# A change to a kernel

A Trainium2 kernel in raw Bass. Each change is traced through the code before it is run; then its result is given, and at the end why.

## The inputs

From the reference program:

~~~python
D_MODEL = 1024
BATCH = 1
SEQ = 512
DEPTH = 2
HEAD_DIM = 64
N_DIFF = 4
DIFF_V = 2 * HEAD_DIM
N_FOX = 8
N_SB = 8
N_BRANCH = 3
D_FF = 2816
Q_BLOCK = 128
EPS = 1e-6
SUBLN_EPS = 1e-5
A_QK = N_DIFF * 2 * HEAD_DIM
W_A = N_DIFF * DIFF_V
W_B = N_FOX * HEAD_DIM
W_C = N_SB * HEAD_DIM
IN_SIZES = (A_QK, A_QK, W_A, W_B, W_B, W_B, N_FOX, W_C, W_C, W_C, N_BRANCH * D_MODEL)
N_IN = 9 * 512 + N_FOX + N_BRANCH * D_MODEL
kernel_name = "hybrid_diff_fox_stickbreak_macaron"
_drawn_inputs = setup_inputs
def setup_inputs(seed: int = 0) -> dict:
    key = jax.random.key(seed)
    ks = jax.random.split(key, 24)
    f32 = jnp.float32
    def nrm(k, shape, fan_in):
        return jax.random.normal(k, shape, f32) * fan_in ** -0.5
    def gain(k, shape):
        return 1.0 + 0.05 * jax.random.normal(k, shape, f32)
    return {
        "x": jax.random.normal(ks[0], (BATCH, SEQ, D_MODEL), f32),
        "ffn1_norm": gain(ks[1], (DEPTH, D_MODEL)),
        "ffn1_w1": nrm(ks[2], (DEPTH, D_MODEL, D_FF), D_MODEL),
        "ffn1_w3": nrm(ks[3], (DEPTH, D_MODEL, D_FF), D_MODEL),
        "ffn1_w2": nrm(ks[4], (DEPTH, D_FF, D_MODEL), D_FF),
        "mix_norm": gain(ks[5], (DEPTH, D_MODEL)),
        "w_in": nrm(ks[6], (DEPTH, D_MODEL, N_IN), D_MODEL),
        "forget_bias": jax.random.uniform(ks[7], (DEPTH, N_FOX), f32, 1.0, 4.0),
        "diff_lq1": 0.1 * jax.random.normal(ks[8], (DEPTH, HEAD_DIM), f32),
        "diff_lk1": 0.1 * jax.random.normal(ks[9], (DEPTH, HEAD_DIM), f32),
        "diff_lq2": 0.1 * jax.random.normal(ks[10], (DEPTH, HEAD_DIM), f32),
        "diff_lk2": 0.1 * jax.random.normal(ks[11], (DEPTH, HEAD_DIM), f32),
        "diff_subln": gain(ks[12], (DEPTH, DIFF_V)),
        "proj_a": nrm(ks[13], (DEPTH, W_A, D_MODEL), W_A),
        "proj_b": nrm(ks[14], (DEPTH, W_B, D_MODEL), W_B),
        "proj_c": nrm(ks[15], (DEPTH, W_C, D_MODEL), W_C),
        "w_out": nrm(ks[16], (DEPTH, D_MODEL, D_MODEL), D_MODEL),
        "ffn2_norm": gain(ks[17], (DEPTH, D_MODEL)),
        "ffn2_w1": nrm(ks[18], (DEPTH, D_MODEL, D_FF), D_MODEL),
        "ffn2_w3": nrm(ks[19], (DEPTH, D_MODEL, D_FF), D_MODEL),
        "ffn2_w2": nrm(ks[20], (DEPTH, D_FF, D_MODEL), D_FF),
        "final_norm": gain(ks[21], (D_MODEL,)),
    }
def setup_inputs(seed=0):
    import zlib
    import numpy as np
    out = dict(_drawn_inputs(seed))
    spreads = {}
    factors = {'diff_lq1': 3.531, 'diff_lk2': 3.203}
    for name, (base, spread) in spreads.items():
        noise = np.random.default_rng([zlib.crc32(name.encode()), seed]).standard_normal(out[name].shape)
        drawn = base * np.exp(spread * noise) if base else spread * noise
        out[name] = __import__('jax').numpy.asarray(drawn.astype(out[name].dtype))
    for name, factor in factors.items():
        out[name] = (out[name] * factor).astype(out[name].dtype)
    return out
~~~

## The kernel

This version passes the check below. Parts that the changes do not touch are left out, as marked.

~~~python
from contextlib import ExitStack, contextmanager
import math
import numpy as np
import concourse.bass as bass
from concourse import mybir
F32 = mybir.dt.float32
F32R = mybir.dt.float32r
BF16 = mybir.dt.bfloat16
F16 = mybir.dt.float16
ACT = mybir.ActivationFunctionType
ALU = mybir.AluOpType
AX_X = mybir.AxisListType.X
P = 128
D_MODEL, SEQ, DEPTH, D_FF = 1024, 512, 2, 2816
# ... lines 15 to 17 left out
ND = D_MODEL // P
NF = D_FF // P
NQ = SEQ // P
NT = 4
# ... lines 22 to 24 left out
UNIT = 8
SLOTS = 3
QK_TILES = 18
# ... lines 28 to 32 left out
LAYER_UNITS = 2 * (FFN_A_UNITS + W2_UNITS * ND) + HEAD_UNITS * NT + TAIL_UNITS * ND // 2 + OUT_UNITS
N_UNITS = DEPTH * LAYER_UNITS
assert LAYER_UNITS % SLOTS == 0 and FFN_A_UNITS % SLOTS == 0 and OUT_UNITS % SLOTS == 0
Q_OFF = [P * i * (i + 1) // 2 for i in range(NQ)]
K_OFF = [P * (j * NQ - j * (j - 1) // 2) for j in range(NQ)]
TRI = P * NQ * (NQ + 1) // 2
PT_OFF = K_OFF[:-1] + [K_OFF[-1] + P]
PT_SIZE = TRI + P
# ... lines 41 to 43 left out
GAINS = 3 * DEPTH + 1
P_GAIN = 0
P_SUBLN = P_GAIN + GAINS * ND
P_FB = P_SUBLN + DEPTH
P_WF = P_FB + DEPTH
P_END = P_WF + DEPTH * ND * N_FOX
# ... lines 50 to 59 left out
class Counts:
    def __init__(self, eng, sems):
        self.eng = eng
        self.reg, self.more, self.base = {}, {}, {}
        for s in sems:
            self.reg[s] = eng.alloc_register(f"count_{len(self.reg)}_{eng.engine}".replace(".", "_"))
            eng.reg_mov(self.reg[s], 0)
            self.more[s], self.base[s] = 0, 0
    def value(self, sem, ahead=0):
        if self.base[sem] is None:
            self.base[sem] = self.eng.snap(self.reg[sem])
        return self.base[sem] + (self.more[sem] + ahead)
    def skip(self, sem, n=1):
        self.more[sem] += n
    def next(self, sem, n=1):
        self.more[sem] += n
        return self.value(sem)
    def peek(self, sem, n=1):
        return self.value(sem, n)
    def fold(self):
        for s, n in self.more.items():
            if n:
                self.eng.reg_add(self.reg[s], self.reg[s], n)
            self.more[s] = 0
            self.base[s] = None
    def read(self):
        for s in self.reg:
            self.base[s] = self.eng.snap(self.reg[s])
    @contextmanager
    def turns(self, first, last):
        self.fold()
        with self.eng.Fori(first, last) as i:
            self.read()
            yield i
            self.fold()
        self.read()
def trunk(nc, x, stream, params, lambdas, const, const_r, const_b, out):
    ctx = ExitStack()
    with ctx:
        def sb(name, cols, dt=F32):
            return ctx.enter_context(nc.sbuf_tensor(name, [P, cols], dt))
        O_HI, O_LO = 0, 3 * NT * SEQ
        QK = 2 * O_LO
        PT_HI = QK + QK_TILES * SEQ
        PT_LO = PT_HI + PT_SIZE
        AREA = PT_LO + PT_SIZE
# ... lines 106 to 114 left out
        area = sb("area", AREA, F32R)
# ... lines 116 to 129 left out
        def g_hi(f):
            return area[:, f * 2 * SEQ:f * 2 * SEQ + SEQ]
        def g_lo(f):
            return area[:, f * 2 * SEQ + SEQ:(f + 1) * 2 * SEQ]
        def half(hd):
            return slice(hd * HEAD, (hd + 1) * HEAD)
        def qk_tile(n):
            return area[:, QK + n * SEQ:QK + (n + 1) * SEQ]
# ... lines 138 to 141 left out
        def q_rest(branch, hd):
            return qk_tile(16 + hd if branch == 2 else branch * 8 + 4 + hd)
        def k_bias(branch, hd):
            return qk_tile(branch * 8 + 6 + hd)
        run_rounded = q_rest(0, 0)
        def val(branch, part):
            at = V_AT[branch] + part * (V_AT[branch + 1] - V_AT[branch]) // 2
            return v_area[:, at:at + (V_AT[branch + 1] - V_AT[branch]) // 2]
        def val_block(branch, head, part, j):
            at = j * P if branch == 0 else j * 3 * HEAD + head * HEAD
            return val(branch, part)[:, at:at + P]
        def tile(k):
            return scratch[:, k * SEQ:(k + 1) * SEQ]
        def first_square(d):
            return (tile(4), tile(6), bias_l[:], rstd[:])[d % 4]
        prob = [scratch[:, 2 * SEQ:2 * SEQ + TRI], scratch[:, 2 * SEQ + TRI:2 * SEQ + 2 * TRI]]
        acc = tile(7)
        ps = ctx.enter_context(nc.psum_tensor("ps", [P, 8, SEQ], F32))
        AUX, OB, SB0 = 2, 3, 4
        def slot(w, k, b=0):
            return w[:, (k * UNIT + b) * P:(k * UNIT + b + 1) * P]
        def stick_bank(j):
            spare = P if j == NQ - 1 else 0
            return ps[:, SB0 + j, spare:spare + (NQ - j) * P]
        def sem(name):
            return ctx.enter_context(nc.semaphore(name))
        x_landed = [sem(f"x_landed{k}") for k in range(2)]
        small_landed = sem("small_landed")
        const_set = sem("const_set")
        landed = [sem(f"landed{k}") for k in range(SLOTS)]
        w_hi_set = sem("w_hi_set")
        w_set = sem("w_set")
        unit_done = sem("unit_done")
# ... lines 175 to 180 stand in the diff
        u_hi_set = sem("u_hi_set")
        u_set = sem("u_set")
        ms_set = sem("ms_set")
        rstd_set = sem("rstd_set")
        gate_in = sem("gate_in")
        gate_out = sem("gate_out")
        up_set = sem("up_set")
        hid_set = sem("hid_set")
        g_hi_set = sem("g_hi_set")
        g_set = sem("g_set")
        lam_in = sem("lam_in")
        lam_out = sem("lam_out")
        wf_hi_set = sem("wf_hi_set")
        wf_set = sem("wf_set")
        forget_mm = sem("forget_mm")
        forget_in = sem("forget_in")
        forget_out = sem("forget_out")
        staged = sem("staged")
        qk_hi_set = sem("qk_hi_set")
# ... lines 200 to 222 left out
        tail_read = sem("tail_read")
        m_mid = sem("m_mid")
        m_hi_set = sem("m_hi_set")
        m_set = sem("m_set")
# ... lines 227 to 230 left out
        def _(sp):
            half = ND * SEQ // 2
            sp.dma_start(par[:], params).then_inc(x_landed[0], 16)
            sp.dma_start(cst[:], const).then_inc(x_landed[0], 16)
            sp.dma_start(h[:, 0:half], x[:, 0:half]).then_inc(x_landed[0], 16)
            counts = Counts(sp, [w_set])
            def load(unit, k):
                sp.dma_start(w_raw[:, k * UNIT * P:(k + 1) * UNIT * P], stream[unit, :, :]).then_inc(landed[k], 16)
            load(0, 0)
            sp.dma_start(h[:, half:], x[:, half:]).then_inc(x_landed[1], 16)
            load(1, 1)
            load(2, 2)
            sp.dma_start(scratch[:, 0:ROUNDED * P], const_r).then_inc(small_landed, 16)
            sp.dma_start(scratch[:, 1024:1024 + 2 * SEQ], const_b).then_inc(small_landed, 16)
            sp.dma_start(scratch[:, 5 * SEQ:6 * SEQ], lambdas).then_inc(small_landed, 16)
            with counts.turns(0, N_UNITS // SLOTS) as i:
                for k in range(SLOTS):
                    sp.wait_ge(w_set, counts.next(w_set))
                    sp.dma_start(w_raw[:, k * UNIT * P:(k + 1) * UNIT * P],
                                 stream[bass.ds(i * SLOTS + SLOTS + k, 1), :, :].rearrange("a p n -> p (a n)")
                                 ).then_inc(landed[k], 16)
            for d in range(ND):
                sp.wait_ge(y_set, d + 1)
                sp.dma_start(out[:, d * SEQ:(d + 1) * SEQ], tile(d)).then_inc(stored, 16)
            sp.wait_ge(stored, 16 * ND)
            for k in range(SLOTS):
                sp.wait_ge(landed[k], 16 * (N_UNITS // SLOTS + 1))
# ... lines 258 to 268 stand in the diff
                return pe.matmul(dst, lo, x_hi, start=False, stop=stop, **kw)
            def u(k):
                return u_hi[:, k * SEQ:(k + 1) * SEQ], u_lo[:, k * SEQ:(k + 1) * SEQ]
            def u_unit(bank, k, part=(0, UNIT), first=False):
                if part[0] == 0:
                    pe.wait_ge(w_set, c.next(w_set))
                for b in range(*part):
                    if first:
                        pe.wait_ge(u_set, c.next(u_set))
                    last = three(ps[:, bank, :], slot(w_hi, k, b), slot(w_lo, k, b), *u(b),
                                 start=b == 0, stop=b == UNIT - 1)
                return last
            def sum_of_squares():
                pe.wait_ge(acc_set, c.next(acc_set, ND))
                pe.matmul(ps[:, 7, :], ones, acc, start=True, stop=True).then_inc(ms_set, 1)
            def ffn():
                pe.wait_ge(up_set, c.next(up_set))
                u_unit(0, 0, first=True).then_inc(unit_done, 1)
                sum_of_squares()
                u_unit(1, 1).then_inc(unit_done, 2)
                c.skip(w_set)
                with c.turns(0, NF // 3) as _i:
# ... lines 291 to 296 left out
                with c.turns(0, ND // 2) as _i:
                    for d in range(2):
                        pe.wait_ge(h_set, c.next(h_set))
                        for k in range(W2_UNITS):
                            pe.wait_ge(w_set, c.next(w_set))
                            for b in range(min(UNIT, NF - k * UNIT)):
# ... lines 303 to 307 left out
                                last = three(ps[:, 6 + d, :], slot(w_hi, k, b), slot(w_lo, k, b),
                                             g_hi(f), g_lo(f), start=f == 0, stop=f == NF - 1)
                            last.then_inc(unit_done, 1)
                c.skip(g_set, NF)
            def forget():
                pe.wait_ge(const_set, 2)
                pe.wait_ge(wf_set, c.next(wf_set))
                for k in range(ND):
                    at = PT_HI + k * P
                    last = three(ps[:, AUX, :], area[:, at:at + P], area[:, at + ND * P:at + ND * P + P], *u(k),
                                 start=k == 0, stop=k == ND - 1)
                last.then_inc(forget_mm, 1)
                pe.wait_ge(rstd_set, c.next(rstd_set))
            def scores(branch, hd):
                for i in range(NQ):
                    pe.matmul(ps[:, SB0 + i, i * P:(i + 1) * P], ident_b, causal_b, start=True, stop=True)
                for i in range(NQ):
# ... lines 325 to 328 left out
                    pe.matmul(dst, q_rest(branch, hd)[:, m], k_bias(branch, hd)[:, 0:n], start=False, stop=True,
                              skip_group_check=True).then_inc(score_set, 1)
            def turn_probs(buf):
                for i in range(NQ):
                    pe.wait_ge(prob_set, c.next(prob_set))
                    for j in range(i + 1):
                        at = Q_OFF[i] + j * P
                        last = pe.transpose(ps[:, SB0 + j, (i - j) * P:(i - j + 1) * P], prob[buf][:, at:at + P], ident)
                last.then_inc(probs_turned, 1)
            def turn_values(st):
                for j in range(NQ):
                    last = pe.transpose(ps[:, AUX, j * P:(j + 1) * P], tile(st)[:, j * P:(j + 1) * P], ident)
                last.then_inc(turned, 1)
            def wide_keys(j):
                n = max(WIDE, (NQ - j) * P)
                end = PT_OFF[j] + (NQ - j) * P
                return n, area[:, PT_HI + end - n:PT_HI + end], area[:, PT_LO + end - n:PT_LO + end]
            def weighted(branch, head, first, final):
# ... lines 347 to 349 left out
                for j in range(NQ):
# ... lines 351 to 353 left out
                    last = three(ps[:, OB, SEQ - n:SEQ], v_hi, v_lo, w_hi_j, w_lo_j,
                                 start=first and j == 0, stop=final and j == NQ - 1)
                if final:
                    last.then_inc(o_mm, 1)
            def stick_scores(hd):
# ... lines 359 to 361 left out
                for j in range(NQ):
# ... lines 363 to 366 left out
                    pe.matmul(dst, k[:, m], q_rest(2, hd)[:, SEQ - n:], start=False, stop=True,
                              skip_group_check=True).then_inc(score_set, 1)
            def stick_sums():
                for i in range(NQ):
                    pe.wait_ge(pt_set, c.next(pt_set))
                    n, *parts = wide_keys(i)
                    for j in range(i + 1):
                        width = max(WIDE, (NQ - j) * P)
                        for part in parts:
                            last = pe.matmul(ps[:, SB0 + j, width - n:width], negtri_r if i == j else negones_r,
                                             part, start=False, stop=i == NQ - 1, skip_group_check=True)
                        if i == NQ - 1:
                            last.then_inc(stick_set, 1)
            def diff_norm(bank=AUX):
                pe.wait_ge(o_sq, c.next(o_sq))
                pe.matmul(ps[:, bank, :], ones, tile(7), start=True, stop=True).then_inc(o_ms, 1)
            def unit(k, first_block=0, end=UNIT, first=False):
                last = u_unit(k % 2, k % SLOTS, (first_block, end), first)
                if end == UNIT:
                    last.then_inc(unit_done, 1)
            def rest_of_tile(unit):
# ... lines 388 to 396 stand in the diff
                pe.wait_ge(qk_set, c.next(qk_set, 2))
                scores(0, 0)
                unit(1, 2, 7)
                pe.wait_ge(exp_set, c.next(exp_set, NQ))
                scores(0, 1)
                c.skip(exp_set, NQ)
                unit(1, 7)
            def heads(before):
                if before:
                    rest_of_tile(unit)
                    pe.wait_ge(staged, c.next(staged))
                    unit(2)
                    turn_probs(0)
                else:
                    unit(0, first=True)
                    sum_of_squares()
                    forget()
                    unit(1)
                    pe.wait_ge(staged, c.next(staged))
                    unit(2)
                pe.wait_ge(staged, c.next(staged))
                unit(3, 0, 3)
                if before:
                    weighted(0, 0, True, True)
                unit(3, 3, 5)
# ... lines 422 to 427 stand in the diff
                unit(4, 0, 6)
                if before:
                    pe.wait_ge(o_rstd, c.next(o_rstd))
                turn_values(0)
                stick_sums()
                unit(4, 6)
                pe.wait_ge(staged, c.next(staged))
                unit(5, 0, 3)
                weighted(2, 0, True, False)
                stick_scores(1)
                unit(5, 3)
                pe.wait_ge(staged, c.next(staged))
                unit(6, 0, 7)
                stick_sums()
                unit(6, 7)
                pe.wait_ge(staged, c.next(staged))
                unit(7, 0, 4)
                weighted(2, 1, False, True)
                pe.wait_ge(rows_set, c.next(rows_set))
                pe.wait_ge(qk_set, c.next(qk_set, 2))
                scores(1, 0)
                turn_values(1)
                unit(7, 4)
                pe.wait_ge(staged, c.next(staged))
                unit(8, 0, 2)
                turn_probs(0)
                unit(8, 2)
                weighted(1, 0, True, False)
                pe.wait_ge(rows_set, c.next(rows_set))
                scores(1, 1)
# ... lines 458 to 464 stand in the diff
                    if end == UNIT:
                        last.then_inc(unit_done, 1)
                rest_of_tile(gate)
                pe.wait_ge(v_set, c.peek(v_set))
                gate(2, 0, 5)
                turn_probs(0)
                gate(2, 5, 7)
                weighted(0, 0, True, True)
                gate(2, 7)
                diff_norm(SB0)
                c.skip(o_rstd)
                tail()
            def branch_products(k0, b0, banks, waits):
                for n, branch in enumerate(TAIL_ORDER):
                    if branch == 0:
                        pe.wait_ge(o_set, c.peek(o_set))
                    pe.wait_ge(tail_read, c.peek(tail_read, waits[n]))
                    for k in range(NT):
                        b = b0 + n * NT + k
# ... lines 484 to 486 left out
                        at = (branch * NT + k) * SEQ
                        last = three(ps[:, banks[n], :], slot(w_hi, s, b), slot(w_lo, s, b),
                                     area[:, O_HI + at:O_HI + at + SEQ], area[:, O_LO + at:O_LO + at + SEQ],
                                     start=k == 0, stop=k == NT - 1)
                        if b == UNIT - 1 or k == NT - 1:
                            last.then_inc(unit_done if b == UNIT - 1 else proj_mm, 1)
            def tail():
# ... lines 494 to 496 left out
                def gates(before):
                    for k in range(3):
                        pe.wait_ge(tail_read, c.peek(tail_read, before + k))
                        u_unit(k, k).then_inc(unit_done, 1)
                with c.turns(0, ND // 2 - 1) as _i:
# ... lines 502 to 504 left out
                    c.skip(tail_read, 12)
                products()
                gates(10)
                c.skip(tail_read, 12)
                def out_blocks(d, blocks):
                    for b in blocks:
                        if d == 0:
                            pe.wait_ge(m_set, c.next(m_set))
                        last = three(ps[:, 6 + d % 2, :], slot(w_hi, d % SLOTS, b), slot(w_lo, d % SLOTS, b),
                                     area[:, M_HI + b * SEQ:M_HI + (b + 1) * SEQ],
                                     area[:, M_LO + b * SEQ:M_LO + (b + 1) * SEQ], start=b == 0, stop=b == UNIT - 1)
                    return last
                for d in range(2):
                    pe.wait_ge(h_set, c.next(h_set))
                    pe.wait_ge(tail_read, c.peek(tail_read, (2, 7)[d]))
# ... lines 520 to 527 left out
                c.skip(w_set)
            with c.turns(0, DEPTH) as _l:
# ... lines 530 to 536 left out
        wf_bank = area[:, PT_HI:PT_HI + 2 * ND * P]
# ... lines 538 to 546 left out
        def keys(part, j):
            return area[:, part + PT_OFF[j]:part + PT_OFF[j] + (NQ - j) * P]
# ... lines 549 to 554 left out
        def half_val(branch, hd, part):
            at = 2 * hd * HEAD
            return val(branch, part).rearrange("p (j e) -> p j e", j=NQ)[:, :, at:at + HEAD]
        @block.scalar
        def _(act):
            c = Counts(act, [*landed, unit_done, act_done, h_set, ms_set, gate_in, hid_set, forget_in,
                             staged, turned, score_set, max_set, probs_turned, sp_set, stick_set, o_mm, o_ms,
                             o_norm, tail_read, m_mid])
            def hi(dst, src):
                return act.activation(dst, src, ACT.Copy)
            def split(k, after=True):
# ... lines 566 to 568 left out
                hi(w_hi[:, k * UNIT * P:(k + 1) * UNIT * P], w_raw[:, k * UNIT * P:(k + 1) * UNIT * P]
# ... lines 570 to 584 left out
            def hidden(at, k0, k1):
# ... lines 586 to 590 left out
                hi(area[:, bass.ds(at, SEQ)], tile(3)).then_inc(g_hi_set, 1)
            def ffn(gain):
# ... lines 593 to 596 left out
                with c.turns(0, NF // 3) as i:
                    for f in range(3):
                        hidden(i * (6 * SEQ) + (f + 1) * (2 * SEQ), 2 * f % SLOTS, (2 * f + 1) % SLOTS)
                with c.turns(0, ND // 2) as i:
                    for d in range(2):
                        for k in range(W2_UNITS):
                            split(k)
                        follow((i * 2 + d) * SEQ, gain + (i * 2 + d))
            def forget(layer):
                for k in range(ND):
                    dst = wf_bank[:, k * P:(k + 1) * P].rearrange("p (r n) -> p r n", n=N_FOX)
                    last = hi(dst, wf_source(layer, k))
                last.then_inc(wf_hi_set, 1)
                norm()
                split_qk(2, 0, 0)
                act.wait_ge(forget_in, c.next(forget_in))
                act.activation(tile(2), tile(3), ACT.Abs).then_inc(act_done, 1)
                act.wait_ge(act_done, c.next(act_done))
                act.activation(tile(2), tile(2), ACT.Exp, scale=-1.0).then_inc(act_done, 1)
                act.wait_ge(act_done, c.next(act_done))
# ... lines 617 to 622 stand in the diff
            def qk_hi(branch, which, k):
                act.wait_ge(staged, c.next(staged))
                for hd in range(2):
                    src = tile(k % 2)[half(hd), :]
                    if which == 0:
                        hi(q_twice(branch, hd)[half(1 - hd), :], src)
                        last = hi(q_twice(branch, hd)[half(hd), :], src)
                    else:
                        last = hi(k_both(branch, hd)[half(hd), :], src)
                        if branch != 2:
                            last = hi(k_bias(branch, hd)[half(hd), :], src)
                last.then_inc(qk_hi_set, 1)
            def exps(buf):
                for i in range(NQ):
                    act.wait_ge(max_set, c.next(max_set))
                    act.activation(query_block(buf, i), ps[:, SB0 + i, 0:(i + 1) * P], ACT.Exp,
                                   bias=neg_max(buf, i), accum_out=total(buf, i)).then_inc(exp_set, 1)
            def turned_hi():
                act.wait_ge(probs_turned, c.next(probs_turned))
                for j in range(NQ):
                    hi(keys(PT_HI, j), ps[:, SB0 + j, 0:(NQ - j) * P]).then_inc(pt_hi_set, 1)
# ... lines 644 to 656 left out
            def softplus_hi():
                for j in range(NQ):
                    act.wait_ge(sp_set, c.next(sp_set))
                    hi(keys(PT_HI, j), key_block(1, j)).then_inc(pt_hi_set, 1)
            def stick_weights():
# ... lines 662 to 664 left out
                for j in range(NQ):
                    act.wait_ge(act_done, c.next(act_done))
                    hi(keys(PT_HI, j), key_block(0, j)).then_inc(pt_hi_set, 1)
            def values_hi(branch):
                act.wait_ge(turned, c.next(turned))
                if branch == 0:
                    hi(val(0, 0), ps[:, AUX, :]).then_inc(v_hi_set, 1)
                else:
                    for hd in range(2):
                        hi(half_val(branch, hd, 0), half_tile(hd)).then_inc(v_hi_set, 1)
            def output_hi(branch, t):
                at = (t + branch * NT) * SEQ + O_HI
                if branch == 0:
                    act.wait_ge(o_norm, c.next(o_norm))
                    hi(area[:, bass.ds(at, SEQ)], tile(7)).then_inc(o_hi_set, 1)
                else:
                    act.wait_ge(o_mm, c.next(o_mm))
                    hi(area[:, bass.ds(at, SEQ)], ps[:, OB, :]).then_inc(o_hi_set, 1)
# ... lines 683 to 688 left out
                               scale=1.0 / (2 * HEAD)).then_inc(act_done, 1)
                act.wait_ge(act_done, c.next(act_done))
                act.activation(tile(7), tile(7), ACT.Exp, scale=-0.5).then_inc(o_rstd, 1)
            def rest_of_tile(t, project):
                values_hi(0)
                turned_hi()
                split(0)
                c.skip(score_set, NQ)
                exps(0)
                output_hi(1, t - 1)
                c.skip(score_set, NQ)
                exps(1)
                split(1)
                if project:
                    qk_hi(2, 0, 0)
                turned_hi()
            def heads(t, before):
                if before:
                    rest_of_tile(t, project=True)
# ... lines 708 to 713 stand in the diff
                split(2)
                if before:
                    output_rstd()
                stick_logs()
                softplus_hi()
                if before:
                    output_hi(0, t - 1)
                split(0)
                values_hi(2)
                stick_weights()
                split(1)
                qk_hi(1, 0, 3)
                stick_logs()
                softplus_hi()
                qk_hi(1, 2, 4)
                c.skip(staged)
                split(2)
                stick_weights()
                split(0)
                c.skip(score_set, NQ)
                exps(0)
                output_hi(2, t)
                values_hi(1)
                split(1)
                turned_hi()
                qk_hi(0, 0, 6)
                qk_hi(0, 2, 7)
                c.skip(staged)
                split(2)
                c.skip(score_set, NQ)
                exps(1)
# ... lines 745 to 751 stand in the diff
                split(2)
                output_rstd(SB0)
                output_hi(0, NT - 1)
                def gates(splits=True):
                    for k in range(3):
                        if splits:
                            split(k)
                        act.wait_ge(tail_read, c.next(tail_read))
                        act.activation(tile(1 + k), tile(6 * (k % 2)), ACT.Sigmoid).then_inc(gate_out, 1)
                def mixed_hi(at):
                    c.skip(tail_read, 3)
                    act.wait_ge(m_mid, c.next(m_mid))
                    hi(area[:, bass.ds(at, SEQ)], tile(4)).then_inc(m_hi_set, 1)
                def pair(at):
                    split(0)
                    mixed_hi(at + M_HI)
                    split(1)
                    split(2)
                    gates()
# ... lines 771 to 773 left out
                with c.turns(0, ND // 2 - 1) as i:
# ... lines 775 to 781 left out
            c.skip(h_set, 2)
            c.skip(tail_read, 9)
# ... lines 784 to 795 left out
            hi(cst_b[:], scratch[:, 0:IN_BF16 * P])
            hi(cst_r[:], scratch[:, IN_BF16 * P:ROUNDED * P]).then_inc(const_set, 1)
# ... lines 798 to 800 left out
            with c.turns(0, DEPTH) as layer:
# ... lines 802 to 806 left out
        def _(dve):
            c = Counts(dve, [w_hi_set, unit_done, vec_done, h_set, sq_set, acc_set, u_hi_set, rstd_set, gate_out,
                             gate_in, up_set, g_hi_set, wf_hi_set, forget_mm, forget_in, forget_out, qk_hi_set,
                             v_hi_set, score_set, exp_set, log_set, pt_hi_set, o_rstd, o_norm, o_hi_set,
                             proj_mm, tail_read, m_mid, m_hi_set, prob_set, qk_set])
# ... lines 812 to 817 left out
            def u_part(at, gain):
                dve.wait_ge(u_hi_set, c.next(u_hi_set))
                dve.scalar_tensor_tensor(u_lo[:, bass.ds(at, SEQ)], h[:, bass.ds(at, SEQ)], times(gain),
                                         u_hi[:, bass.ds(at, SEQ)].bitcast(F32), ALU.mult, ALU.subtract
                                         ).then_inc(u_set, 1)
            def add_square(square):
                dve.wait_ge(sq_set, c.next(sq_set))
                dve.tensor_tensor(acc, acc, square, ALU.add).then_inc(acc_set, 1)
                dve.wait_ge(acc_set, c.next(acc_set))
            def update(at, bank, factor, gain):
                dve.scalar_tensor_tensor(h[:, bass.ds(at, SEQ)], ps[:, bank, :], factor,
                                         h[:, bass.ds(at, SEQ)], ALU.mult, ALU.add).then_inc(h_set, 1)
# ... lines 830 to 832 left out
            def hidden(at, pair, k0, k1):
                a, b, e, v = tile(0), tile(1), tile(2), tile(3)
                dve.wait_ge(unit_done, c.next(unit_done))
                dve.tensor_tensor(a, ps[:, 2 * pair, :], rstd[:], ALU.mult).then_inc(gate_in, 1)
                c.skip(gate_in)
                split(k0)
                dve.wait_ge(unit_done, c.next(unit_done))
                dve.tensor_tensor(b, ps[:, 2 * pair + 1, :], rstd[:], ALU.mult).then_inc(up_set, 1)
                dve.wait_ge(up_set, c.next(up_set))
                dve.wait_ge(gate_out, c.next(gate_out))
                dve.tensor_tensor(v, e, b, ALU.mult).then_inc(hid_set, 1)
                split(k1)
                dve.wait_ge(g_hi_set, c.next(g_hi_set))
                lo(area[:, bass.ds(at + SEQ, SEQ)], v, area[:, bass.ds(at, SEQ)]).then_inc(g_set, 1)
            def ffn(gain):
# ... lines 848 to 851 left out
                with c.turns(0, NF // 3) as i:
                    for f in range(3):
                        hidden(i * (6 * SEQ) + (f + 1) * (2 * SEQ), (f + 1) % 3, 2 * f % SLOTS, (2 * f + 1) % SLOTS)
                dve.memset(acc, 0.0).then_inc(vec_done, 1)
                dve.wait_ge(vec_done, c.next(vec_done))
                with c.turns(0, ND // 2) as i:
                    for d in range(2):
                        for k in range(W2_UNITS - 1):
                            dve.wait_ge(unit_done, c.next(unit_done))
                            split(k)
                        dve.wait_ge(unit_done, c.next(unit_done))
                        update((i * 2 + d) * SEQ, 6 + d, 0.5, gain + (i * 2 + d))
                        split(2)
            def forget(layer):
                dve.wait_ge(wf_hi_set, c.next(wf_hi_set))
                for k in range(ND):
                    dst, hi_part = (wf_bank[:, (n + k) * P:(n + k + 1) * P].rearrange("p (r n) -> p r n", n=N_FOX)
                                    for n in (ND, 0))
                    last = lo(dst, wf_source(layer, k), hi_part)
                last.then_inc(wf_set, 1)
                dve.wait_ge(rstd_set, c.next(rstd_set))
# ... lines 873 to 883 stand in the diff
                dve.wait_ge(forget_in, c.next(forget_in))
                dve.tensor_scalar(neg, y, -1.0, 0.0, ALU.mult, ALU.max).then_inc(vec_done, 1)
                dve.wait_ge(vec_done, c.next(vec_done))
                dve.wait_ge(forget_out, c.next(forget_out))
                dve.tensor_tensor_scan(run, soft, neg, 0.0, ALU.add, ALU.add).then_inc(forget_in, 1)
                dve.wait_ge(forget_in, c.next(forget_in))
                dve.wait_ge(forget_out, c.next(forget_out))
                run_hi = run_rounded.bitcast(F32)
                lo(soft, run, run_rounded).then_inc(vec_done, 1)
                dve.wait_ge(vec_done, c.next(vec_done))
                def mask(k):
                    return cst[:, C_MASK + k:C_MASK + k + 1]
                dve.scalar_tensor_tensor(bias_l[:], run_hi, mask(0), base_l[:], ALU.mult, ALU.add).then_inc(vec_done, 1)
                dve.wait_ge(vec_done, c.next(vec_done))
                dve.scalar_tensor_tensor(bias_l[:], soft, mask(1), bias_l[:], ALU.mult, ALU.add).then_inc(vec_done, 1)
                dve.wait_ge(vec_done, c.next(vec_done))
# ... lines 900 to 912 stand in the diff
            def take(k, scale):
                if k >= 2:
                    dve.wait_ge(qk_set, c.peek(qk_set, 0))
                dve.wait_ge(unit_done, c.next(unit_done))
                dve.scalar_tensor_tensor(tile(k % 2), ps[:, k % 2, :], scale, rstd[:], ALU.mult, ALU.mult
                                         ).then_inc(staged, 1)
            def stage_qk(branch, which, k):
                stage(k, SCALE if which == 0 else 1.0)
                qk_lo(branch, which, k)
            def qk_lo(branch, which, k):
                dve.wait_ge(qk_hi_set, c.next(qk_hi_set))
                for hd in range(2):
                    src = tile(k % 2)[half(hd), :]
                    if which == 0:
                        last = lo(q_rest(branch, hd)[half(hd), :], src, q_twice(branch, hd)[half(hd), :])
                    else:
                        last = lo(k_both(branch, hd)[half(1 - hd), :], src, k_both(branch, hd)[half(hd), :])
                last.then_inc(qk_set, 1)
                c.skip(qk_set)
            def rows(head, branch, hd):
                o = half(1 - hd)
                dve.tensor_scalar(q_rest(branch, hd)[o, :], bias_l[o, :], cst[o, bass.ds(head + C_SEL, 1)], None,
                                  ALU.mult).then_inc(rows_set, 1)
            def block_max(buf, i):
# ... lines 937 to 940 left out
                dve.tensor_scalar(neg_max(buf, i), top, -1.0, None, ALU.mult).then_inc(max_set, 1)
            def softmax(buf, done):
                for i in range(NQ + 1):
                    if i < NQ:
                        block_max(buf, i)
                    if i > 0:
# ... lines 947 to 950 left out
                        dve.tensor_scalar(q, q, inverse(buf, i - 1), None, ALU.mult).then_inc(done, 1)
                        c.skip(done)
            def difference(layer):
                dve.wait_ge(vec_done, c.peek(vec_done, 0))
                for i in range(NQ + 1):
                    if i < NQ:
                        block_max(1, i)
                    if i > 0:
# ... lines 959 to 961 left out
                        dve.tensor_scalar(inverse(1, i - 1), inverse(1, i - 1), lam[:, bass.ds(layer, 1)],
                                          None, ALU.mult).then_inc(vec_done, 1)
                        dve.wait_ge(vec_done, c.next(vec_done))
                        dve.scalar_tensor_tensor(query_block(0, i - 1), query_block(1, i - 1), inverse(1, i - 1),
                                                 query_block(0, i - 1), ALU.mult, ALU.add).then_inc(prob_set, 1)
            def turned_lo():
                for j in range(NQ):
                    dve.wait_ge(pt_hi_set, c.next(pt_hi_set))
                    lo(keys(PT_LO, j), ps[:, SB0 + j, 0:(NQ - j) * P], keys(PT_HI, j)).then_inc(pt_set, 1)
            def stick_softplus():
                c.skip(score_set, NQ)
                for j in range(NQ):
                    dve.wait_ge(log_set, c.next(log_set))
                    k = key_block(1, j)
                    dve.scalar_tensor_tensor(k, stick_bank(j), 0.0, k, ALU.max, ALU.add).then_inc(sp_set, 1)
                for j in range(NQ):
                    dve.wait_ge(pt_hi_set, c.next(pt_hi_set))
                    lo(keys(PT_LO, j), key_block(1, j), keys(PT_HI, j)).then_inc(pt_set, 1)
            def stick_lo():
                for j in range(NQ):
                    dve.wait_ge(pt_hi_set, c.next(pt_hi_set))
                    lo(keys(PT_LO, j), key_block(0, j), keys(PT_HI, j)).then_inc(pt_set, 1)
            def values_lo(branch):
# ... lines 985 to 987 left out
                else:
                    dve.wait_ge(v_hi_set, c.next(v_hi_set, 2))
                    for hd in range(2):
                        last = lo(half_val(branch, hd, 1), half_tile(hd), half_val(branch, hd, 0))
                    last.then_inc(v_set, 1)
            def output_lo(branch, t, layer):
                at = (t + branch * NT) * SEQ
                src = ps[:, OB, :]
                if branch == 0:
                    dve.wait_ge(o_rstd, c.next(o_rstd))
                    dve.scalar_tensor_tensor(tile(7), ps[:, OB, :], lam[:, bass.ds(layer + 2, 1)], tile(7),
                                             ALU.mult, ALU.mult).then_inc(o_norm, 1)
# ... lines 1000 to 1002 left out
                lo(area[:, bass.ds(at + O_LO, SEQ)], src, area[:, bass.ds(at + O_HI, SEQ)]).then_inc(o_set, 1)
# ... lines 1004 to 1021 left out
            def heads(t, layer, before):
                if before:
# ... lines 1024 to 1030 left out
                if before:
# ... lines 1032 to 1056 left out
            def gates(splits=True):
                for k in range(3):
# ... lines 1059 to 1062 left out
                    dve.tensor_tensor(tile(6 * (k % 2)), ps[:, k, :], rstd[:], ALU.mult).then_inc(tail_read, 1)
                    c.skip(tail_read)
                    if splits:
                        split(k)
                dve.wait_ge(gate_out, c.next(gate_out, 3))
            def mix(banks, at, inside):
                m, part = tile(4), tile(5)
                for b in range(3):
                    if b in inside:
                        dve.wait_ge(proj_mm, c.next(proj_mm))
                    elif inside == (0, 2):
                        dve.wait_ge(unit_done, c.next(unit_done))
                    dve.tensor_tensor(part if b else m, tile(1 + b), ps[:, banks[b], :], ALU.mult
                                      ).then_inc(tail_read, 1)
                    dve.wait_ge(tail_read, c.next(tail_read))
                    if b:
                        done = m_mid if b == 2 else vec_done
                        dve.tensor_tensor(m, m, part, ALU.add).then_inc(done, 1)
                        dve.wait_ge(done, c.next(done))
                    if b == 1 and inside == (0, 2):
                        split(0)
                dve.wait_ge(m_hi_set, c.next(m_hi_set))
                lo(area[:, bass.ds(at + M_LO, SEQ)], m, area[:, bass.ds(at + M_HI, SEQ)]).then_inc(m_set, 1)
# ... lines 1086 to 1092 stand in the diff
                output_lo(0, NT - 1, layer)
                def pair(at):
                    mix((5, 6, 3), at, (0, 2))
                    used(1)
                    used(2)
                    gates()
                    mix((7, 4, 5), at + SEQ, (1,))
                gates(splits=False)
                with c.turns(0, ND // 2 - 1) as i:
                    pair(i * (2 * SEQ))
                    gates()
                pair((ND - 2) * SEQ)
                dve.memset(acc, 0.0).then_inc(vec_done, 1)
                dve.wait_ge(vec_done, c.next(vec_done))
                for d in range(ND):
                    dve.wait_ge(unit_done, c.next(unit_done))
                    update(d * SEQ, 6 + d % 2, 1.0, gain + d)
                    split(d % SLOTS)
                dve.wait_ge(unit_done, c.next(unit_done))
# ... lines 1112 to 1115 left out
            dve.sem_inc(tail_read, 9)
            c.skip(up_set, 3)
            c.skip(h_set, 2)
            c.skip(tail_read, 9)
# ... lines 1120 to 1131 left out
            n = DEPTH * 2
            pairs = tile(4)[:, 0:n * HEAD]
            dve.tensor_tensor(pairs, SQ[:, 0:n * HEAD], SQ[:, n * HEAD:2 * n * HEAD], ALU.mult).then_inc(vec_done, 1)
# ... lines 1135 to 1137 left out
            for layer in range(DEPTH):
# ... lines 1139 to 1141 left out
                dve.tensor_scalar(lam[:, layer:layer + 1], lam[:, layer:layer + 1], -lam_init(layer), None,
                                  ALU.add).then_inc(vec_done, 1)
                dve.wait_ge(vec_done, c.next(vec_done))
                dve.tensor_scalar(lam[:, 2 + layer:3 + layer], par[:, P_SUBLN + layer:P_SUBLN + layer + 1],
                                  1.0 - lam_init(layer), None, ALU.mult).then_inc(vec_done, 1)
# ... lines 1147 to 1149 left out
            with c.turns(0, DEPTH) as layer:
# ... lines 1151 to 1154 left out
            for d in range(ND):
                g = P_GAIN + 3 * DEPTH * ND + d
                dve.scalar_tensor_tensor(tile(d), h[:, d * SEQ:(d + 1) * SEQ], par[:, g:g + 1], rstd[:],
                                         ALU.mult, ALU.mult).then_inc(y_set, 1)
def constants():
    k, q = np.arange(P)[:, None], np.arange(P)[None, :]
    c = np.zeros((P, C_END), np.float32)
# ... lines 1162 to 1169 left out
    for g, sign in enumerate((-1, -1, 1, 1)):
        c[:, C_MASK + g] = sign * (group == g)
    c[:, C_EPS], c[:, C_EPS + 1] = EPS, SUBLN_EPS
    r = np.zeros((P, ROUNDED * P), np.float32)
# ... lines 1174 to 1181 left out
    b = np.zeros((P, 2 * SEQ), np.float32)
# ... lines 1183 to 1188 left out
def weight_stream(a):
    empty = np.zeros((1, P, UNIT, P), np.float32)
    branch = {"a": 0, "b": 3 * 512, "c": 9 * 512 + N_FOX - 3 * 512}
    gate0 = 9 * 512 + N_FOX
    def columns(w, at, n=1):
        return w[:, at:at + n * P].reshape(ND, P, n, P).transpose(2, 1, 0, 3)
    def ffn(w1, w3, w2):
        both = np.stack([columns(w1, 0, NF), columns(w3, 0, NF)], 1).reshape(2 * NF, P, UNIT, P)
        down = w2.reshape(NF, P, ND, P).transpose(2, 1, 0, 3)
        down = np.concatenate([down, np.zeros((ND, P, W2_UNITS * UNIT - NF, P), np.float32)], 2)
        down = down.reshape(ND, P, W2_UNITS, UNIT, P).transpose(0, 2, 1, 3, 4).reshape(-1, P, UNIT, P)
        both = [both[:2], empty, both[2:]]
        return both + [down]
    parts = []
    for n in range(DEPTH):
        parts += ffn(a["ffn1_w1"][n], a["ffn1_w3"][n], a["ffn1_w2"][n])
        w_in = a["w_in"][n]
        for t in range(NT):
# ... lines 1207 to 1209 left out
        proj = np.concatenate([a[f"proj_{'abc'[b]}"][n].reshape(NT, P, ND, P) for b in TAIL_ORDER], 0)
# ... lines 1211 to 1218 left out
def small_params(a):
    p = np.zeros((P, P_END), np.float32)
    gains = []
    for n in range(DEPTH):
# ... lines 1223 to 1230 left out
def lambda_rows(a):
    rows = [a[f"diff_l{x}{m}"][n] for x in "qk" for n in range(DEPTH) for m in (1, 2)]
# ... lines 1233 to 1251 left out
~~~

## The check

Each version is built for the chip and then run in the instruction-level simulator with its race detector on. The run must end, and the outputs must be finite and agree with the reference within bounds. A version can fail by a data race, a semaphore race, a deadlock, NaN or inf, wrong values, a read of memory that it has not written, or a refusal by the build. The simulator fills memory that was never written with NaN and refuses most reads of bytes that still belong to an earlier tile.

## Change 1, to the kernel above

~~~diff
--- before.py
+++ after.py
@@ -175,6 +175,7 @@
         vec_done = sem("vec_done")
         act_done = sem("act_done")
         zeros_set = sem("zeros_set")
+        pads_set = sem("pads_set")
         h_set = sem("h_set")
         sq_set = sem("sq_set")
         acc_set = sem("acc_set")
@@ -258,11 +259,20 @@
         @block.gpsimd
         def _(pool):
             pool.memset(v_area[:].bitcast(F32), 0.0).then_inc(zeros_set, 1)
+            for layer in range(DEPTH):
+                pool.wait_ge(forget_mm, layer + 1)
+                pool.memset(q_rest(2, 0)[half(1), :].bitcast(F32), 0.0).then_inc(pads_set, 1)
+                pool.wait_ge(pads_set, 4 * layer + 1)
+                pool.memset(q_rest(2, 1)[half(0), :].bitcast(F32), 0.0).then_inc(pads_set, 1)
+                for n, part in enumerate((PT_HI, PT_LO)):
+                    pool.wait_ge(pads_set, 4 * layer + 2 + n)
+                    zeros = area[:, part + PT_OFF[-1] - P:part + PT_OFF[-1]]
+                    pool.memset(zeros.bitcast(F32), 0.0).then_inc(pads_set, 1)
         @block.tensor
         def _(pe):
             c = Counts(pe, [w_set, u_set, acc_set, rstd_set, up_set, g_set, h_set, wf_set, staged,
                             rows_set, qk_set, v_set, exp_set, prob_set, pt_set, o_sq, o_rstd, o_set,
-                            tail_read, m_set])
+                            tail_read, m_set, pads_set])
             def three(dst, hi, lo, x_hi, x_lo, start, stop, **kw):
                 pe.matmul(dst, hi, x_hi, start=start, stop=False, **kw)
                 pe.matmul(dst, hi, x_lo, start=False, stop=False, **kw)
@@ -388,9 +398,8 @@
                 pe.wait_ge(staged, c.next(staged, 2))
                 unit(0, 0, 3)
                 turn_values(0)
-                unit(0, 3, 7)
+                unit(0, 3)
                 turn_probs(1)
-                unit(0, 7)
                 unit(1, 0, 2)
                 weighted(1, 1, False, True)
                 pe.wait_ge(rows_set, c.next(rows_set, 2))
@@ -422,6 +431,8 @@
                 if before:
                     diff_norm()
                 pe.wait_ge(qk_set, c.next(qk_set, 2))
+                if not before:
+                    pe.wait_ge(pads_set, c.next(pads_set, 4))
                 stick_scores(0)
                 unit(3, 5)
                 pe.wait_ge(staged, c.next(staged))
@@ -458,7 +469,7 @@
                 c.skip(exp_set, 2 * NQ)
             def mixer():
                 heads(False)
-                with c.turns(1, NT) as _t:
+                for _t in range(1, NT):
                     heads(True)
                 def gate(k, first_block=0, end=UNIT):
                     last = u_unit(k, k, (first_block, end))
@@ -617,6 +628,11 @@
                 act.activation(tile(2), tile(2), ACT.Ln, bias=1.0).then_inc(forget_out, 1)
                 act.wait_ge(forget_in, c.next(forget_in))
                 hi(run_rounded, tile(4)).then_inc(forget_out, 1)
+            def key_bias():
+                act.wait_ge(forget_in, c.next(forget_in))
+                for branch in (1, 0):
+                    for hd in range(2):
+                        hi(k_bias(branch, hd)[half(1 - hd), :], tile(6)[half(1 - hd), :])
             def split_qk(branch, which, k):
                 split(k % SLOTS)
                 qk_hi(branch, which, k)
@@ -708,6 +724,7 @@
                     qk_hi(2, 2, 1)
                 else:
                     split_qk(2, 2, 1)
+                    key_bias()
                 c.skip(staged)
                 if before:
                     output_square()
@@ -745,7 +762,7 @@
             def mixer(layer, gain):
                 forget(layer)
                 heads(0, False)
-                with c.turns(1, NT) as t:
+                for t in range(1, NT):
                     heads(t, True)
                 rest_of_tile(NT, project=False)
                 output_square()
@@ -873,11 +890,6 @@
                 stage_qk(2, 0, 0)
                 y, soft, neg, run = tile(3), tile(2), tile(6), tile(4)
                 dve.wait_ge(forget_mm, c.next(forget_mm))
-                for part in (PT_HI, PT_LO):
-                    zeros = area[:, part + PT_OFF[-1] - P:part + PT_OFF[-1]]
-                    dve.memset(zeros.bitcast(F32), 0.0)
-                for hd in range(2):
-                    dve.memset(q_rest(2, hd)[half(1 - hd), :].bitcast(F32), 0.0)
                 dve.tensor_tensor(y, ps[:, AUX, :], rstd[:], ALU.mult).then_inc(vec_done, 1)
                 dve.wait_ge(vec_done, c.next(vec_done))
                 dve.tensor_scalar(y, y, par[:, bass.ds(layer + P_FB, 1)], None, ALU.add).then_inc(forget_in, 1)
@@ -900,13 +912,8 @@
                 stage(1, 1.0)
                 dve.scalar_tensor_tensor(neg, run_hi, mask(2), base_r[:], ALU.mult, ALU.add).then_inc(vec_done, 1)
                 dve.wait_ge(vec_done, c.next(vec_done))
-                for branch in (1, 0):
-                    for hd in range(2):
-                        o = half(1 - hd)
-                        last = dve.scalar_tensor_tensor(k_bias(branch, hd)[o, :], soft[o, :], mask(3)[o, :],
-                                                        neg[o, :], ALU.mult, ALU.add)
-                last.then_inc(vec_done, 1)
-                dve.wait_ge(vec_done, c.next(vec_done))
+                dve.scalar_tensor_tensor(neg, soft, mask(3), neg, ALU.mult, ALU.add).then_inc(forget_in, 1)
+                c.skip(forget_in)
             def stage(k, scale):
                 take(k, scale)
                 split(k % SLOTS)
@@ -1086,7 +1093,7 @@
             def mixer(layer, gain):
                 forget(layer)
                 heads(0, layer, False)
-                with c.turns(1, NT) as t:
+                for t in range(1, NT):
                     heads(t, layer, True)
                 rest_of_tile(NT, layer, project=False)
                 used(2)
~~~

### Trace

1. The diff in order.
 - New semaphore `pads_set`.
 - GpSimd gains four memsets per layer: `q_rest(2, 0)[half(1), :]`, `q_rest(2, 1)[half(0), :]`, and the 128-column pad in PT_HI and in PT_LO, gated by `forget_mm`. PE counts `pads_set`.
 - In PE's `rest_of_tile`, block 7 of unit 0 moves ahead of `turn_probs(1)`.
 - In PE's `heads(False)`, a wait for four `pads_set` precedes `stick_scores(0)`.
 - The tile loop is unrolled in Python on PE, ScalarE and VectorE.
 - ScalarE gains `key_bias()`, which reads `tile(6)` and writes `k_bias` halves after a `forget_in` wait.
 - VectorE loses the pad memsets. Its four `k_bias` writes become one in-place update of `neg` with `.then_inc(forget_in, 1)` and `c.skip(forget_in)`.

2. Pad addresses. TRI = 1280, K_OFF[3] = 1152, PT_OFF[3] = 1280, PT_SIZE = 1408. The pads are columns 1152 to 1279 of each part. QK = 12288, PT_HI = 21504, PT_LO = 22912. `keys(part, 2)` ends at 896 + 256 = 1152 and `keys(part, 3)` starts at 1280, so key writes miss the pads. The bytes are those the removed VectorE memsets wrote.

3. Could GpSimd clear bytes that something still uses? `wf_bank` spans 21504 to 23551 and covers the PT_HI pad; `forget()` reads it and puts `last.then_inc(forget_mm, 1)` on its last product. FFN tiles g(20) and g(21) cover columns 20480 to 22527, hence qk tiles 16 and 17 and the PT_HI pad. PE read them earlier in its own stream, and their writers are ordered through `g_set`. The Trainium skill's tensor-engine page says matmuls start and complete in program order, so `forget_mm` also covers the previous layer's stick products. It rises once per layer, and the waits are 1 and 2. Nothing earlier remains in flight.

4. Is the clear finished before its first reader? GpSimd chains its own waits: layer 0 waits 1, 2, 3; layer 1 waits 5, 6, 7. PE waits 4, then 8, through `c.next(pads_set, 4)` under `if not before`, once per layer. Neither `stick_scores(0)` nor the first `stick_sums()`, the readers of the padded rows and columns, can pass it. The later `stick_scores(1)` follows in PE order. `qk_lo(2, 0, 0)` writes `q_rest(2, hd)[half(hd), :]`, the opposite partitions. All `pads_set` increments come from GpSimd in a chain.

5. Are the operands legal on GpSimd? They are SBUF ranges starting at partition 64 or 0, bitcast to F32, the form of the `v_area` memset there. No PSUM is touched.

6. Moved block 7. `unit(0, 3)` runs blocks 3 to 7 without waiting on `w_set` (its part does not begin at 0), then increments `unit_done`. Could the earlier increment free something `turn_probs(1)` needs? It vouches for bank 0, slot 0 and the preceding `turn_values(0)` read of `tile(0)`; all are finished by then. `turn_probs(1)` reads prob[1], columns 2304 and up, and announces itself through `probs_turned`, which ScalarE's `turned_hi` awaits. The `gate` form takes the same arguments. PE waits for no more before that increment than it did, so no cycle appears here. The VectorE body of `rest_of_tile` is left out.

7. Unrolling. The counts were folded at loop edges; now `more` just grows by the same amounts over t = 1, 2, 3. `heads(0, ...)` and `rest_of_tile(NT, ...)` already pass integers for t, so `bass.ds(at, SEQ)` sees a familiar type. The depth loop still folds. PE carries one more count register, but one loop's snaps go away.

8. `forget_in` counts. VectorE increments at the bias add, the scan and the new update: three per layer. Its own counter takes `next`, `next`, `skip`. ScalarE takes one wait before Abs, one before `hi(run_rounded, ...)`, one in `key_bias()`: three. The `vec_done` increment removed goes with its `c.next`. Layer 1 waits for 4, 5, 6 on both sides.

9. Can `key_bias()` stall ScalarE in a cycle? VectorE reaches the update after `stage(1, 1.0)`, which needs unit 1 from PE and the slot 1 high split from ScalarE. That split is in `split_qk(2, 2, 1)`, ahead of `key_bias()`. PE's unit 1 needs nothing later from ScalarE. `qk_lo(2, 2, 1)` comes after the update. The chain ends.

10. Value of the bias rows. Formerly `soft * mask(3) + neg` went straight to rounded `k_bias`; now it goes to fp32 `neg` and a Copy rounds it into the same halves `half(1 - hd)`. `soft`, `mask(3)` and `neg` cover all 128 partitions, and the earlier `neg` write is awaited by `vec_done`. The in-place update uses identical patterns. The numbers match.

11. Is `k_bias` ready for PE? `scores(1, 0)` waits for `qk_set`, which VectorE gives after `qk_hi_set` from `qk_hi(1, 2, 4)`, later on ScalarE than `key_bias()`. The skill calls that queue strict FIFO, and the kernel puts one increment on the last of several copies. Old readers and g writers precede via `forget_mm` and `forget_in`.

12. Who overwrites `tile(6)`, columns 3072 to 3583, while ScalarE reads it? VectorE's visible staging writes tiles 0 and 1. prob[1] covers it, and `stick_softplus` writes there only after `log_set`. The first writer should be ScalarE's `stick_logs`, whose body is left out. That is a read followed by a write on one FIFO engine. Its `score_set` wait does not itself cover `key_bias()`, since `qk_set` for tile 0 rests on earlier ScalarE work. The page's measured same-engine failure on VectorE is read-after-write; for write-after-read the Trainium skill does not say. VectorE's `take` does wait on its own `qk_set` before reusing a tile, so this place stays partly open. `split(2)` stands between.

13. Weighing. No count disagrees and no cross-engine access is loose. The riskiest new access is `key_bias()` reading `tile(6)`, ordered by `act.wait_ge(forget_in, c.next(forget_in))` ahead. The residual risk is a race report on that same-engine reuse. The forecast is a pass.

Verdict before the run: it passes the check (chance of passing: 73 in 100).

### Result

The version passed the check. It also gave the right result on a Trainium2 chip.

## Why change 1 passed

A near version failed with a data race:

~~~text
RaceCondition: Serialization hazard (Pool instruction with Q7 core 0 writing SBUF partitions 64-79 then Pool instruction with Q7 core 4 writing SBUF partitions 64-79): the earlier instruction is Pool instruction #6 and engine Pool is only synchronized with Pool instructions through #5 when the current instruction issues; two Q7 cores both reading, or both writing, the same 16 SBUF partitions at the same time can corrupt data and hang the Pool engine (seen on trn2 hardware). Make the Pool engine wait for the earlier instruction's completion before it issues the current one.
Earlier instruction:
[cut]
~~~

From that version to this one:

~~~diff
--- before.py
+++ after.py
@@ -259,14 +259,14 @@
         @block.gpsimd
         def _(pool):
-            c = Counts(pool, [forget_mm])
             pool.memset(v_area[:].bitcast(F32), 0.0).then_inc(zeros_set, 1)
-            with c.turns(0, DEPTH) as _l:
-                pool.wait_ge(forget_mm, c.next(forget_mm))
-                for hd in range(2):
-                    pool.memset(q_rest(2, hd)[half(1 - hd), :].bitcast(F32), 0.0)
-                for part in (PT_HI, PT_LO):
+            for layer in range(DEPTH):
+                pool.wait_ge(forget_mm, layer + 1)
+                pool.memset(q_rest(2, 0)[half(1), :].bitcast(F32), 0.0).then_inc(pads_set, 1)
+                pool.wait_ge(pads_set, 4 * layer + 1)
+                pool.memset(q_rest(2, 1)[half(0), :].bitcast(F32), 0.0).then_inc(pads_set, 1)
+                for n, part in enumerate((PT_HI, PT_LO)):
+                    pool.wait_ge(pads_set, 4 * layer + 2 + n)
                     zeros = area[:, part + PT_OFF[-1] - P:part + PT_OFF[-1]]
-                    last = pool.memset(zeros.bitcast(F32), 0.0)
-                last.then_inc(pads_set, 1)
+                    pool.memset(zeros.bitcast(F32), 0.0).then_inc(pads_set, 1)
         @block.tensor
         def _(pe):
@@ -433,5 +433,5 @@
                 pe.wait_ge(qk_set, c.next(qk_set, 2))
                 if not before:
-                    pe.wait_ge(pads_set, c.next(pads_set))
+                    pe.wait_ge(pads_set, c.next(pads_set, 4))
                 stick_scores(0)
                 unit(3, 5)
~~~

The place most easily broken is GpSimd's run of memsets with different start partitions. `q_rest(2, 0)[half(1), :]` starts at partition 64, so Q7 core 0 writes 64-79. The two pad memsets cover all 128 partitions from 0, so core 4 writes 64-79.

The near version issued all four memsets with no wait between them and one increment on `last`. Its message reports Pool #6, core 0 writing 64-79, then core 4 writing 64-79, with Pool synchronized only through #5. The pair is the `half(1)` memset and a full-height pad memset, first the PT_HI one; the `half(0)` memset covers partitions 0-63 and cannot be the later write.

Here every memset increments `pads_set`. `pool.wait_ge(pads_set, 4 * layer + 1)` holds everything after the `half(1)` memset until that memset has completed: values 1 and 5 for the two layers. The count of four on PE, `c.next(pads_set, 4)`, gives 4 and 8, so the readers still wait for all of them.

The deciding rule is the message's: two Q7 cores writing the same 16 partitions at once. The Trainium skill's GPSIMD page supports it, stating that consecutive Pool instructions are not a barrier between cores.

The trace in hindsight. Step 4 holds the deciding line: it lists the Pool waits 1, 2, 3 and 5, 6, 7. It uses them only to reach PE's readers; no step asks whether different Q7 cores overlap on partitions 64-79, so the real risk closes by luck of the right line.

Step 3 is false where it says g(20) and g(21) cover "qk tiles 16 and 17 and the PT_HI pad": those tiles end at 22527, and the pad is 22656 to 22783. `wf_bank` does cover it, so the order by `forget_mm` stands.

Step 8 ends with a slip: in layer 1 ScalarE waits for 4, 5 and 6, while VectorE waits for 4 and 5 only and skips 6; the counts still agree.

Steps 6, 9 and 12 rested on left-out lines. The result settles step 12's doubt for this run: no race was reported on `tile(6)`.

To carry over. When several GpSimd compute instructions write overlapping partitions from different start partitions, check that Pool waits for the earlier one's completion, directly or through another engine's semaphore, before issuing the later; program order does not order the Q7 cores.
